# A change to a kernel

A Trainium2 kernel in raw Bass. Each change is traced through the code before it is run; then its result is given, and at the end why.

## The inputs

From the reference program:

~~~python
D_MODEL = 1024
BATCH = 1
SEQ = 512
DEPTH = 1
D_MIX = D_MODEL
HEAD_DIM = 64
NSA_HEADS = 8
NSA_KV_HEADS = 2
NSA_GROUP = NSA_HEADS // NSA_KV_HEADS
RWKV_HEADS = 8
D_NSA = NSA_HEADS * HEAD_DIM
D_RWKV = RWKV_HEADS * HEAD_DIM
D_KV = NSA_KV_HEADS * HEAD_DIM
CMP_LEN = 32
CMP_STRIDE = 16
CMP_HIDDEN = 128
SEL_LEN = 64
SEL_TOPN = 16
WINDOW = 512
Q_CHUNK = 64
RANK_W = 64
RANK_A = 64
RANK_G = 128
D_RWKV_IN = 3 * D_RWKV + RANK_W + RANK_A + RANK_G
RWKV_SIZES = (D_RWKV, D_RWKV, D_RWKV, RANK_W, RANK_A, RANK_G)
COL_SIZES = (D_NSA, D_KV, D_KV, D_KV, D_KV, D_KV, D_KV, 3 * NSA_HEADS, D_RWKV_IN)
D_IN = D_NSA + 6 * D_KV + 3 * NSA_HEADS + D_RWKV_IN
PEER_HEADS = 8
PEER_N_KEYS = 128
PEER_N_EXPERTS = PEER_N_KEYS * PEER_N_KEYS
PEER_D_QUERY = 256
PEER_TOPK = 16
PEER_CHUNK = 128
EPS = 1e-6
GN_EPS = 64e-5
kernel_name = 'hymba_nsa_rwkv7_peer_block'
~~~

The reference program's inputs, by name, type and shape:

~~~text
x: float32 [1, 512, 1024]
norm_mix_g: float32 [1, 1024]
w_in: float32 [1, 1024, 3096]
cmp_k_pe: float32 [1, 32, 64]
cmp_k_w1: float32 [1, 2048, 128]
cmp_k_w2: float32 [1, 128, 64]
cmp_v_pe: float32 [1, 32, 64]
cmp_v_w1: float32 [1, 2048, 128]
cmp_v_w2: float32 [1, 128, 64]
rwkv_mu: float32 [1, 1792]
rwkv_w0: float32 [1, 512]
rwkv_w2: float32 [1, 64, 512]
rwkv_a0: float32 [1, 512]
rwkv_a2: float32 [1, 64, 512]
rwkv_g2: float32 [1, 128, 512]
rwkv_k_k: float32 [1, 512]
rwkv_k_a: float32 [1, 512]
rwkv_r_k: float32 [1, 8, 64]
rwkv_ln_w: float32 [1, 8, 64]
rwkv_ln_b: float32 [1, 8, 64]
w_out: float32 [1, 1024, 1024]
norm_ffn_g: float32 [1, 1024]
peer_w_q: float32 [1, 1024, 2048]
peer_sub_keys: float32 [1, 8, 2, 128, 128]
peer_u: float32 [1, 16384, 1024]
peer_v: float32 [1, 16384, 1024]
norm_final_g: float32 [1024]
~~~

## The kernel

This version passes the check below. Parts that the changes do not touch are left out, as marked.

~~~python
from contextlib import ExitStack
import concourse.bass as bass
from concourse import mybir
ALU = mybir.AluOpType
ACT = mybir.ActivationFunctionType
F32 = mybir.dt.float32
U32 = mybir.dt.uint32
AX = mybir.AxisListType.X
P = 128
T = 512
NT = T // P
D = 1024
DC = D // P
HD = 64
NH = 8
EPS = 1e-6
# ... lines 17 to 31 left out
class Space:
    def __init__(self, whole, at, end):
        self.whole, self.at, self.end = whole, at, end
    def take(self, *shape):
        n = 1
        for s in shape:
            n *= s
        assert self.at + n <= self.end, (self.at, n, self.end)
        v = self.whole[:, self.at:self.at + n]
        self.at += n
        if len(shape) == 2:
            v = v.rearrange("p (a b) -> p a b", b=shape[1])
        elif len(shape) == 3:
            v = v.rearrange("p (a b c) -> p a b c", b=shape[1], c=shape[2])
        elif len(shape) == 4:
            v = v.rearrange("p (a b c d) -> p a b c d", b=shape[1], c=shape[2], d=shape[3])
        return v
# ... lines 49 to 52 left out
class Steps:
    def __init__(self, sem, names):
        self.sem, self.names, self.k = sem, list(names), 0
        self.place = {n: j + 1 for j, n in enumerate(self.names)}
        assert len(self.place) == len(self.names)
    def done(self, ins, name):
        assert self.names[self.k] == name, (self.names[self.k], name)
        self.k += 1
        ins.then_inc(self.sem, 1)
    def await_(self, eng, name, i=0):
        eng.wait_ge(self.sem, i * len(self.names) + self.place[name] + 1)
    def await_last_run(self, eng, i):
        eng.wait_ge(self.sem, i * len(self.names) + 1)
def project(nc, K):
    sb, ps, sem = K.sb, K.ps, K.sem
    mem = Space(sb, K.F0, K.NW)
    K.attn = mem.take(CR, TP)
    K.tok = mem.take(NT, NTOK)
    K.F1 = mem.at
    K.LATE = K.NW - CMP_L * P - CMP_L - 3 * HD
    late = Space(sb, K.LATE, K.NW)
    mem.end = late.at
    K.w1 = late.take(2, CMP_L // 2, P)
    K.pe_t = late.take(2, CMP_L // 2)
    K.w2k = late.take(2, HD)
    K.w2v = late.take(HD)
    K.w1_in, K.pe_in, K.w2_in = sem("w1_in"), sem("pe_in"), sem("w2_in")
    xt = mem.take(NT, D)
    hT = mem.take(DC, T)
    ring = mem.take(2, DC, P)
    wtok = mem.take(DC, NTOK)
    junk = mem.take(D)
    ms = K.stat[:, 0, 0:NT]
    rstd = K.stat[:, 1, 0:NT]
    x_in = [sem(f"x_in{t}") for t in range(NT)]
# ... lines 88 to 90 left out
    squares, eps_added, rooted, inverted = sem("squares"), sem("eps_added"), sem("rooted"), sem("inverted")
    h_scaled, h_turned, hT_kept = sem("h_scaled"), sem("h_turned"), sem("hT_kept")
# ... lines 93 to 95 left out
    K.small_in, K.const_set = small_in, const_set
    with nc.Block() as block:
        @block.sync
        def _(sp):
            for t in range(NT):
                sp.dma_start(xt[:, t, :], K.x[:, t, :]).then_inc(x_in[t], 16)
            sp.dma_start(K.vec, K.vecs).then_inc(small_in, 16)
            with sp.Fori(0, NCH // 2) as i:
                for s in range(2):
                    sp.wait_ge(chunk_out[s], i + 1)
                    sp.dma_start(ring[:, s, :, :].rearrange("p c n -> p (c n)"),
                                 K.w_ch[2 * i + s]).then_inc(w_in[s], 16)
            sp.wait_ge(small_in, 16)
            sp.wait_ge(lora_in, 48)
        @block.gpsimd
        def _(pool):
# ... lines 112 to 116 left out
            def cut(v, pattern, base, cm, fill=0.0, op=ALU.is_ge):
# ... lines 118 to 159 left out
        def _(dve):
            dve.sem_inc(chunk_kept[1], 1)
            for t in range(NT):
# ... lines 163 to 165 left out
                nc.vector.tensor_tensor_reduce(out=junk, in0=xt[:, t, :], in1=xt[:, t, :], scale=1.0,
                                               scalar=0.0, op0=ALU.mult, op1=ALU.add,
                                               accum_out=ms[:, t:t + 1]).then_inc(squares, 1)
# ... lines 169 to 177 left out
            for n in range(8):
                t, c0 = n // 2, 4 * (n % 2)
# ... lines 180 to 194 left out
        def _(act):
            act.sem_inc(chunk_kept[0], 1)
            act.wait_ge(eps_added, 1)
            nc.scalar.activation(rstd, ms, ACT.Sqrt).then_inc(rooted, 1)
            act.dma_start(wtok.rearrange("p c n -> p (c n)"), K.w_tok).then_inc(wtok_in, 16)
            act.dma_start(K.lw[0:64, :], K.lora_w).then_inc(lora_in, 16)
            act.dma_start(K.lw[64:128, :], K.lora_a).then_inc(lora_in, 16)
            act.dma_start(K.lg, K.lora_g).then_inc(lora_in, 16)
            for kv, (w, pe) in enumerate(((K.w1_k, K.pe_k), (K.w1_v, K.pe_v))):
                act.dma_start(K.pe_t[:, kv, :], pe).then_inc(K.pe_in, 16)
                act.dma_start(K.w1[:, kv, :, :].rearrange("p l n -> p (l n)"), w).then_inc(K.w1_in, 16)
            for r in range(2):
                act.dma_start(K.w2k[:, r, :], K.w2_k).then_inc(K.w2_in, 16)
            act.dma_start(K.w2v, K.w2_v).then_inc(K.w2_in, 16)
            with act.Fori(0, NCH // 2) as i:
                act.wait_ge(chunk_out[0], i + 2)
                nc.scalar.copy(K.chunk(2 * i), ps[:, 0, :]).then_inc(chunk_kept[0], 1)
            act.wait_ge(tok_kept, NT)
            g = K.tok[:, :, GL:NTOK]
            nc.scalar.activation(g, g, ACT.Tanh, scale=0.5).then_inc(gate_tanh, 1)
        @block.tensor
        def _(pe):
# ... lines 217 to 219 left out
            for n in range(8):
                t, c0 = n // 2, 4 * (n % 2)
# ... lines 222 to 227 left out
                mm.then_inc(h_turned, 1)
            pe.wait_ge(hT_kept, 8)
# ... lines 230 to 243 left out
def attend(nc, K):
    ps, sem = K.ps, K.sem
    mem = Space(K.sb, K.F1, K.LATE)
# ... lines 247 to 274 left out
        sem(n) for n in ("prob_kept", "prob_turned", "probT_kept", "pv_out", "pv_kept"))
    sum_floored, sum_inverted, coef_kept = sem("sum_floored"), sem("sum_inverted"), sem("coef_kept")
    y_out, yT_kept = sem("y_turned"), sem("yT_kept")
    TASKS = [(hp, t, br) for hp in range(2) for t in range(NT) for br in range(3)]
    N = len(TASKS)
# ... lines 280 to 283 left out
    with nc.Block() as block:
        @block.sync
        def _(sp):
            for b, c in enumerate((CKC, CVC)):
                for g in range(2):
                    for half in range(2):
                        sp.dma_start(src[half * HD:(half + 1) * HD, b, g, :],
                                     K.attn[g * HD:(g + 1) * HD, c, 1:TP]).then_inc(src_in, 16)
            for b, c in enumerate((CKS, CKW)):
                for g in range(2):
                    for half in range(2):
                        sp.dma_start(kdup[half * HD:(half + 1) * HD, b, g, :],
                                     K.attn[g * HD:(g + 1) * HD, c, 1:TP]).then_inc(kdup_in, 16)
            sp.wait_ge(kdup_in, 16 * 8)
        @block.gpsimd
        def _(pool):
            pool.wait_ge(kdup_in, 16 * 8)
            pool.wait_ge(cmp_kept, 2)
            with pool.Fori(0, 2) as g:
                after(pool, pv_out, g * 2 * N - 1)
                nc.gpsimd.tensor_copy(k_g, kdup[:, :, g, :]).then_inc(group_set, 1)
                nc.gpsimd.tensor_copy(kc_g, kcmp[:, g, :]).then_inc(group_set, 1)
                for b, c in enumerate((VS, VW)):
                    nc.gpsimd.tensor_copy(v_g[:, b, :, :], K.tok[:, :, bass.ds(c + g * HD, HD)]).then_inc(group_set, 1)
                nc.gpsimd.tensor_copy(vc_g[0:32, :], vcmp[0:32, g, :]).then_inc(group_set, 1)
        @block.tensor
        def _(pe):
            for s in (score_out, turned, pv_out):
                pe.sem_inc(s, BUF)
            pe.sem_inc(y_out, 1)
# ... lines 314 to 328 left out
            with pe.Fori(0, 2) as g, pe.Fori(0, 2) as r:
                p = g * 2 + r
                done = p * N
                def scores(n):
                    hp, t, br = TASKS[n]
                    half = slice(hp * HD, (hp + 1) * HD)
                    if n == 0:
                        pe.wait_ge(q_set, p + 1)
                        pe.wait_ge(group_set, g * 5 + 5)
                    after(pe, score_kept, done + n - 2)
                    keys = kc_g[half, :] if br == 0 else k_g[half, br - 1, 0:width(t, br)]
                    pe.matmul(ps[:, n % 2, 0:width(t, br)], q_p[half, t * P:(t + 1) * P], keys,
                              start=True, stop=True).then_inc(score_out, 1)
# ... lines 342 to 378 left out
                mm.then_inc(y_out, 1)
        @block.vector
        def _(dve):
            for s in (score_kept, max_kept, nmax_kept, sum_floored, sum_inverted, coef_kept, pv_kept):
                dve.sem_inc(s, BUF)
            dve.sem_inc(yT_kept, 1)
# ... lines 385 to 388 left out
            for kv in range(2):
                for odd in range(2):
                    h = slice(odd * HD, (odd + 1) * HD)
                    for a in range(2):
                        pe_l = spread(pe_t[h, kv, 8 * a:8 * a + 8], CMP_N)
                        for g in range(2):
                            tokens = src[h, kv, g, 16 * a:16 * a + 16 * CMP_N].rearrange(
                                "p (n b o) -> p b o n", b=8, o=2)[:, :, odd, :]
                            nc.vector.tensor_tensor(win[h, kv, 8 * a:8 * a + 8, g, 0:CMP_N], tokens, pe_l,
                                                    ALU.add).then_inc(win_set, 1)
# ... lines 399 to 401 left out
            nc.vector.tensor_tensor(hid2, hid, hid, ALU.mult).then_inc(gelu_dve, 1)
            dve.wait_ge(gelu_dve, 2)
            nc.vector.tensor_scalar(hid2, hid2, GELU_A, 1.0, ALU.mult, ALU.add).then_inc(gelu_dve, 1)
            dve.wait_ge(gelu_dve, 3)
            nc.vector.tensor_tensor(hid3, hid2, hid, ALU.mult).then_inc(gelu_dve, 1)
            dve.wait_ge(gelu_act, 2)
            nc.vector.scalar_tensor_tensor(out=hid2.rearrange("p a b -> p (a b)"),
                                           in0=hid3.rearrange("p a b -> p (a b)"), scalar=1.0,
                                           in1=hid.rearrange("p a b -> p (a b)"),
                                           op0=ALU.add, op1=ALU.mult).then_inc(gelu_dve, 1)
# ... lines 412 to 415 left out
            with dve.Fori(0, 4) as p:
                done = p * N
                def bias(n):
# ... lines 419 to 423 left out
                    nc.vector.scalar_tensor_tensor(out=score[:, n % BUF, 0:w], in0=dist,
                                                   scalar=slope_p[:, hp:hp + 1], in1=ps[:, n % 2, 0:w],
                                                   op0=ALU.mult, op1=ALU.add).then_inc(score_kept, 1)
# ... lines 427 to 431 left out
                def minus_greatest(n):
                    after(dve, max_kept, done + n)
                    nc.vector.tensor_scalar(nmax[:, n % BUF, :], top_s[:, n % BUF, :], FLOOR, -1.0,
                                            ALU.max, ALU.mult).then_inc(nmax_kept, 1)
# ... lines 436 to 439 left out
                def invert_sum(n):
                    after(dve, sum_floored, done + n)
                    nc.vector.reciprocal(inv[:, n % BUF, :], total[:, n % BUF, :]).then_inc(sum_inverted, 1)
                def gate_over_sum(n):
# ... lines 444 to 446 left out
                    nc.vector.tensor_tensor(coef[:, n % BUF, :], inv[:, n % BUF, :], gate_p[:, t, k:k + 1],
                                            ALU.mult).then_inc(coef_kept, 1)
                def add_branch(n):
# ... lines 450 to 454 left out
                    if br == 0:
                        if n == 0:
                            dve.wait_ge(y_out, p + 1)
# ... lines 458 to 464 left out
                nc.vector.tensor_scalar(q_p, K.attn[:, CQ + p, 1:TP], HD ** -0.5, None,
                                        ALU.mult).then_inc(q_set, 1)
# ... lines 467 to 487 left out
                dve.wait_ge(y_out, p + 2)
                nc.vector.tensor_copy(K.yT[:, p, :], ps[:, 6, :]).then_inc(yT_kept, 1)
        @block.scalar
        def _(act):
            act.wait_ge(gelu_dve, 4)
            nc.scalar.activation(hid3, hid3, ACT.Tanh, scale=GELU_B).then_inc(gelu_act, 1)
            act.wait_ge(gelu_act, 1)
            nc.scalar.mul(hid, hid, 0.5).then_inc(gelu_act, 1)
            for s in (prob_kept, turned_kept):
                act.sem_inc(s, BUF)
            with act.Fori(0, 4) as p:
                done = p * N
                def exps(n):
# ... lines 501 to 506 left out
                    nc.scalar.activation(prob[:, b, 0:w], score[:, b, 0:w], ACT.Exp, bias=nmax[:, b, :],
                                         accum_out=total[:, b, :]).then_inc(prob_kept, 1)
                def keep_turned(n):
# ... lines 510 to 513 left out
                    nc.scalar.copy(probT[0:rows, n % 2, 0:w], ps[0:rows, 2 + n % 2, 0:w]).then_inc(turned_kept, 1)
# ... lines 515 to 521 left out
def recur(nc, K):
    ps, sem = K.ps, K.sem
    mem = Space(K.sb, K.F0, K.NW)
    K.w_out_sb = mem.take(8, D)
# ... lines 526 to 534 left out
    S = mem.take(4, HD)
# ... lines 536 to 546 left out
    flat = lambda z: z.rearrange("p a b -> p (a b)")
    bank = lambda b: ps[:, b, :].rearrange("p (a b) -> p a b", b=P)
    wout_in = sem("wout_in")
    K.wout_in = wout_in
# ... lines 551 to 553 left out
    Df = Steps(sem("front_dve_step"), ["sg", "zw", "ld", "za", "a", "kk0", "kk_sq", "scan0", "scan1", "scan2", "scan3",
                                       "lam_rel", "lam_prev", "a1", "norm_floor", "norm_inv", "kk", "k"])
    Af = Steps(sem("front_act_step"), ["xw", "sg", "ld", "a", "norm", "em", "em_exp", "gr", "gi", "gp"])
    Gf = Steps(sem("front_pool_step"), ["diff", "mixed_in", "m"])
    Pf = Steps(sem("front_pe_step"), ["zw", "za", "norm"])
    Dc = Steps(sem("core_dve_step"),
# ... lines 560 to 564 left out
    Ac = Steps(sem("core_act_step"),
# ... lines 566 to 569 left out
    Gc = Steps(sem("core_pool_step"), [f"off{l}{g}" for g in GR for l in LV])
    Pc = Steps(sem("core_pe_step"),
# ... lines 572 to 576 left out
    Dt = Steps(sem("tail_dve_step"), ["oc", "o_sq", "var", "std_inv", "on", "ow", "ob", "o_bonus", "y"])
    At = Steps(sem("tail_act_step"), ["std"])
    Pt = Steps(sem("tail_pe_step"), ["mean", "var"])
# ... lines 580 to 592 left out
    READ = {"zw": (Df, "zw"), "za": (Df, "za"), "zg": (Ac, "zg"), "norm": (Af, "norm"),
            "bonus": (Dc, "bonus"), "b_tok": (Ac, "b_tok"), "k_tok": (Ac, "k_tok"), "v_tok": (Ac, "v_tok"),
            "o": (Ac, "o"), "S": (Dc, "S_add"), "mean": (Dt, "oc"), "var": (Dt, "var")}
# ... lines 596 to 611 left out
    with nc.Block() as block:
        @block.sync
        def _(sp):
            sp.dma_start(flat(K.w_out_sb), K.w_out).then_inc(wout_in, 16)
            sp.wait_ge(wout_in, 16)
        @block.gpsimd
        def _(pool):
            for steps in (Gf, Gc):
                pool.sem_inc(steps.sem, 1)
            tt = nc.gpsimd.tensor_tensor
            def front(j):
                Gf.k = 0
                Gf.await_last_run(pool, j)
                pool.sem_inc(waited, 1)
# ... lines 626 to 633 left out
                pool.sem_inc(waited, 1)
                Gf.done(tt(m, diff, now, ALU.add), "m")
            def core(i, with_tail, with_front):
# ... lines 637 to 642 left out
                if with_front:
                    Gc.await_last_run(pool, i + 1)
# ... lines 645 to 648 left out
        def _(dve):
            vt = nc.vector
            tt, ts, stt = vt.tensor_tensor, vt.tensor_scalar, vt.scalar_tensor_tensor
            mul, add = ALU.mult, ALU.add
            dve.sem_inc(Df.sem, 1)
            dve.sem_inc(Dt.sem, 1)
            vt.memset(flat(S), 0.0).then_inc(Dc.sem, 1)
            def front(j, piece=None):
                for p in range(5) if piece is None else (piece,):
                    if p == 0:
                        Df.k = 0
                        Df.await_last_run(dve, j)
# ... lines 661 to 695 left out
            def tail(j, piece=None):
                for p in range(4) if piece is None else (piece,):
                    if p == 0:
                        Dt.k = 0
                        Dt.await_last_run(dve, j)
# ... lines 701 to 722 left out
            def core(i, with_tail, with_front):
# ... lines 724 to 750 left out
                Dc.await_last_run(dve, i)
                Df.await_last_run(dve, i + 1)
                Af.await_last_run(dve, i + 1)
                Pc.await_last_run(dve, i)
# ... lines 755 to 776 left out
                if with_tail:
                    tail(i - 1, 3)
                    Dt.await_last_run(dve, i)
# ... lines 780 to 803 left out
        def _(act):
            f, copy = nc.scalar.activation, nc.scalar.copy
            for steps in (Af, Ac, At):
                act.sem_inc(steps.sem, 1)
# ... lines 808 to 836 left out
            def core(i, with_tail, with_front):
# ... lines 838 to 855 left out
                if with_tail:
                    Dt.await_last_run(act, i)
# ... lines 858 to 873 left out
                if with_tail:
                    Dt.await_last_run(act, i)
# ... lines 876 to 878 left out
        def _(pe):
            for steps in (Pf, Pc, Pt):
                pe.sem_inc(steps.sem, 1)
# ... lines 882 to 918 left out
            def core(i, with_tail, with_front):
                Pc.k = 0
                held.clear()
                Dc.await_last_run(pe, i)
                Ac.await_last_run(pe, i)
                Df.await_last_run(pe, i + 1)
                Af.await_last_run(pe, i + 1)
                Pc.await_last_run(pe, i)
# ... lines 927 to 1025 left out
                free("o", i)
                for g in GR:
                    h = slice(g * HD, (g + 1) * HD)
                    for c in range(4):
                        dst = ps[h, 3, c * P:(c + 1) * P]
                        pe.matmul(dst, v_tok[:, c, h], RkT[g][:, c, :], start=True, stop=False)
                        pe.matmul(dst, SA[g][:, c, :], RbT[g][:, c, :], start=False, stop=False)
# ... lines 1033 to 1115 stand in the diff
    pos = mem.take(16).bitcast(U32)
    pos_a = mem.take(16).bitcast(U32)
    pos_b = mem.take(16).bitcast(U32)
# ... lines 1119 to 1125 stand in the diff
    key_val, key_idx = mem.take(2, NT, 16), mem.take(2, NT, 16)
# ... lines 1127 to 1140 stand in the diff
                + ["index"])
    R = Steps(sem("route_step"), ["cand", "best", "pos", "cut", "best2", "pos2", "row", "col", "hit_a",
                                  "val_a", "i_a", "hit_b", "val_b", "i_b"])
    G = Steps(sem("gelu_step"), ["sq", "poly", "arg", "sum_inv", "gate", "half", "wt"])
    with nc.Block() as block:
        @block.sync
# ... lines 1147 to 1161 stand in the diff
        def _(pool):
            with pool.Fori(0, N // 2) as i:
                for par in range(2):
                    n = 2 * i + par
                    pool.wait_ge(idx_set, n + 1)
                    for k in range(16):
                        pool.wait_ge(u_used, n * 16 + k + 1)
                        pool.sem_inc(waited, 1)
# ... lines 1170 to 1189 stand in the diff
                mm.then_inc(q_out, 1)
            def scores(h, s):
                m = 2 * h + s
                pe.wait_ge(q_kept, m + 3)
                pe.wait_ge(s_kept, m + 1)
                for t in range(NT):
                    mm = pe.matmul(ps[:, 6 + s, t * P:(t + 1) * P], q_sb[:, t * P:(t + 1) * P],
                                   ring[:, s, DC, :], start=True, stop=True)
                mm.then_inc(s_out, 1)
            def add_rows(n, par):
                pe.wait_ge(y_kept, n + 1)
                for k in range(16):
                    pe.wait_ge(diag_set, n * 16 + k + 1)
# ... lines 1203 to 1226 stand in the diff
            def exps(n, par):
                act.wait_ge(best_neg, n + 1)
                nc.scalar.activation(ex[:, par, :], best[:, par, :], ACT.Exp, bias=nbest[:, par, :],
# ... lines 1230 to 1239 stand in the diff
                        exps(n + 1, 1 - par)
                    G.await_(act, "arg", n)
                    nc.scalar.activation(z2[:, par, :], z2[:, par, :], ACT.Tanh, scale=GELU_B).then_inc(tanh_kept, 1)
                    G.await_(act, "wt", n)
                    for k in range(16):
                        act.wait_ge(v_used, n * 16 + k + 13)
                        nc.scalar.activation(diag[:, k % 4, :], K.ident, ACT.Copy,
# ... lines 1247 to 1261 stand in the diff
            dve.sem_inc(u_used, 16)
# ... lines 1263 to 1273 stand in the diff
                val, num = key_val[:, s, :, :], key_num[:, s, :, :]
# ... lines 1275 to 1294 stand in the diff
                R.k = 0
                b = best[:, par, :]
                def w_(name):
                    R.await_(dve, name, n)
                R.await_last_run(dve, n)
                R.done(v.tensor_tensor(cand, spread(key_val[:, 0, t, :], 16),
                                       over(key_val[:, 1, t, :], 16), ALU.add), "cand")
                w_("cand")
                dve.sem_inc(waited, 1)
                R.done(v.max(b[:, 0:8], flat(cand)), "best")
                w_("best")
                dve.sem_inc(waited, 1)
                R.done(v.max_index(pos[:, 0:8], b[:, 0:8], flat(cand)), "pos")
                R.done(v.match_replace(flat(cand2), b[:, 0:8], flat(cand), -3.0e38), "cut")
                w_("cut")
                dve.sem_inc(waited, 1)
                R.done(v.max(b[:, 8:16], flat(cand2)), "best2")
                w_("best2")
                dve.sem_inc(waited, 1)
                R.done(v.max_index(pos[:, 8:16], b[:, 8:16], flat(cand2)), "pos2")
# ... lines 1315 to 1317 left out
                for s, hit, p_, i_, side in (("a", hit_a, pos_a, i_a, 0), ("b", hit_b, pos_b, i_b, 1)):
# ... lines 1319 to 1321 left out
                    R.done(v.tensor_tensor(hit, hit, over(key_idx[:, side, t, :], 16), ALU.mult), "val_" + s)
                    w_("val_" + s)
                    R.done(v.tensor_reduce(i_, hit, AX, ALU.add), "i_" + s)
                v.tensor_scalar(nbest[:, par, :], b[:, 0:1], -1.0, None, ALU.mult).then_inc(best_neg, 1)
            def number(n, par, first=False):
                R.await_(dve, "i_b", n)
                if not first:
                    dve.wait_ge(v_used, n * 16)
                v.scalar_tensor_tensor(out=idx[:, par, :], in0=i_a, scalar=128.0, in1=i_b, op0=ALU.mult,
                                       op1=ALU.add).then_inc(idx_set, 1)
            def dots(n, t):
                G.k = 0
                par = t % 2
                for k in range(16):
                    dve.wait_ge(u_in[k], n * 16 + 16)
                    v.tensor_tensor_reduce(out=u[:, k, :], in0=u[:, k, :], in1=K.h2[:, t, :], scale=1.0, scalar=0.0,
                                           op0=ALU.mult, op1=ALU.add,
                                           accum_out=z[:, par, k:k + 1]).then_inc(u_used, 1)
                dve.wait_ge(u_used, n * 16 + 32)
                zz, z_ = z2[:, par, :], z[:, par, :]
                G.done(v.tensor_tensor(zz, z_, z_, ALU.mult), "sq")
                G.await_(dve, "sq", n)
                G.done(v.tensor_scalar(zz, zz, GELU_A, 1.0, ALU.mult, ALU.add), "poly")
                G.await_(dve, "poly", n)
                G.done(v.tensor_tensor(zz, zz, z_, ALU.mult), "arg")
                dve.wait_ge(exp_kept, n + 1)
                G.done(v.reciprocal(ex_sum[:, par, :], ex_sum[:, par, :]), "sum_inv")
                G.await_(dve, "sum_inv", n)
                G.done(v.tensor_scalar(gate[:, par, :], ex[:, par, :], ex_sum[:, par, :], 0.5, ALU.mult, ALU.mult), "gate")
                dve.wait_ge(tanh_kept, n + 1)
                G.done(v.scalar_tensor_tensor(out=zz, in0=zz, scalar=1.0, in1=z_, op0=ALU.add, op1=ALU.mult), "half")
                G.await_(dve, "half", n)
                G.done(v.tensor_tensor(wt[:, par, :], zz, gate[:, par, :], ALU.mult), "wt")
            def add_up(n, t):
                par = t % 2
                dve.wait_ge(v_used, n * 16 + 32)
# ... lines 1358 to 1409 stand in the diff
        def sem(name):
            return ctx.enter_context(nc.semaphore(name))
        K = Shared()
        K.sem = sem
        K.x, K.vecs, K.w_ch, K.w_tok = x, vecs, w_ch, w_tok
        K.pe_k, K.pe_v, K.w1_k, K.w1_v, K.w2_k, K.w2_v = pe_k, pe_v, w1_k, w1_v, w2_k, w2_v
        K.lora_w, K.lora_a, K.lora_g = lora_w, lora_a, lora_g
        K.w_out, K.g_ffn, K.wq_sk = w_out, g_ffn, wq_sk
        K.peer_u, K.peer_v, K.g_fin, K.out = peer_u, peer_v, g_fin, out
        K.NW = 52900
        K.sb = sb = ctx.enter_context(nc.sbuf_tensor("sb", [P, K.NW], F32))
        K.ps = ctx.enter_context(nc.psum_tensor("ps", [P, 8, 512], F32))
        keep = Space(sb, 0, K.NW)
        K.ident = keep.take(P)
        K.iota16 = keep.take(16)
        K.stat = keep.take(4, 8)
        K.LOW = keep.at
        K.head_sum = keep.take(P)
        K.m_d = keep.take(P)
        K.m_dt = keep.take(P)
        K.m_off = [keep.take(P) for _ in range(3)]
        K.m_after = keep.take(P)
        K.m_from = keep.take(P)
        K.ones = keep.take(P)
        K.slopes = keep.take(NH)
        K.vec = keep.take(NVEC)
        K.ndist = keep.take(T)
        K.ndcmp = keep.take(NT, 32)
        K.lw = keep.take(T)
        K.lg = keep.take(T)
        K.yT = keep.take(8, T)
        K.prw = keep.take(NRW, TP)
        K.F0 = keep.at
        both = sb[:, K.F0 - NRW * TP:K.F0 + CR * TP].rearrange("p (c t) -> p c t", t=TP)
        def chunk(n):
            return both[:, n, 1:TP]
        K.chunk = chunk
        K.TOP = K.NW - 3 * NT * D
        top = Space(sb, K.TOP, K.NW)
        K.x1 = top.take(NT, D)
        K.h2 = top.take(NT, D)
        K.h2T = top.take(DC, T)
# ... lines 1452 to 1458 stand in the diff
    import numpy as np
    def cols(w, n):
        return np.ascontiguousarray(w.reshape(DC, P, n, P).transpose(2, 1, 0, 3)).reshape(n, P, DC * P)
    def chan(v):
        return v.reshape(-1, P).T
    def pairs(w):
# ... lines 1465 to 1472 left out
    return {
        "x": np.ascontiguousarray(i["x"][0].reshape(NT, P, D).transpose(1, 0, 2)),
# ... lines 1475 to 1479 left out
        "w_tok": np.ascontiguousarray(tok.reshape(DC, P, NTOK).transpose(1, 0, 2)).reshape(P, DC * NTOK),
# ... lines 1481 to 1505 left out
~~~

## The check

Each version is built for the chip and then run in the instruction-level simulator with its race detector on. The run must end, and the outputs must be finite and agree with the reference within bounds. A version can fail by a data race, a semaphore race, a deadlock, NaN or inf, wrong values, a read of memory that it has not written, or a refusal by the build. The simulator fills memory that was never written with NaN and refuses most reads of bytes that still belong to an earlier tile.

## Change 1, to the kernel above

~~~diff
--- before.py
+++ after.py
@@ -1033,83 +1033,17 @@
                         mm = pe.matmul(dst, Sh[h, c, :], rT[h, c, :], start=False, stop=True)
                 Pc.done(mm, "o")
             tiles(pe, front, core, tail)
-def mix(nc, K):
-    ps, sem = K.ps, K.sem
-    mem = Space(K.sb, K.F0 + 8 * D, K.TOP)
-    g_row = mem.take(D)
-    junk = mem.take(D)
-    ms, rstd = K.stat[:, 0, 0:NT], K.stat[:, 1, 0:NT]
-    x_in, g_in = sem("x_again"), sem("g_ffn_in")
-    y_out, x_added, sq_kept, eps_kept, rooted, inverted = (
-        sem(n) for n in ("mixed_out", "x_added", "sq2_kept", "eps2_kept", "rooted2", "inverted2"))
-    h_kept, h_turned = sem("h2_kept"), sem("h2_turned")
-    hT_kept = [sem("h2T_kept_act"), sem("h2T_kept_dve")]
-    with nc.Block() as block:
-        @block.sync
-        def _(sp):
-            sp.dma_start(K.x1.rearrange("p t d -> p (t d)"), K.x.rearrange("p t d -> p (t d)")).then_inc(x_in, 16)
-            sp.dma_start(g_row, K.g_ffn.to_broadcast([P, D])).then_inc(g_in, 16)
-            sp.wait_ge(g_in, 16)
-        @block.tensor
-        def _(pe):
-            pe.wait_ge(K.wout_in, 16)
-            for n in range(2 * NT):
-                t, half = n // 2, n % 2
-                for c in range(8):
-                    mm = pe.matmul(ps[:, n, :], K.yT[:, c, t * P:(t + 1) * P],
-                                   K.w_out_sb[:, c, half * 512:(half + 1) * 512],
-                                   start=(c == 0), stop=(c == 7))
-                mm.then_inc(y_out, 1)
-            for n in range(2 * NT):
-                t, c0 = n // 2, 4 * (n % 2)
-                pe.wait_ge(h_kept, t + 1)
-                for c in range(4):
-                    mm = pe.transpose(ps[:, n, c * P:(c + 1) * P], K.h2[:, t, (c0 + c) * P:(c0 + c + 1) * P],
-                                      K.ident)
-                mm.then_inc(h_turned, 1)
-        @block.scalar
-        def _(act):
-            for t in range(NT):
-                act.wait_ge(eps_kept, t + 1)
-                nc.scalar.activation(rstd[:, t:t + 1], ms[:, t:t + 1], ACT.Sqrt).then_inc(rooted, 1)
-            for n in range(0, 2 * NT, 2):
-                act.wait_ge(h_turned, n + 1)
-                nc.scalar.copy(K.h2T[:, 0:4, (n // 2) * P:(n // 2 + 1) * P],
-                               ps[:, n, :].rearrange("p (c t) -> p c t", c=4)).then_inc(hT_kept[0], 1)
-            act.wait_ge(hT_kept[0], NT)
-        @block.vector
-        def _(dve):
-            v = nc.vector
-            dve.wait_ge(x_in, 16)
-            dve.wait_ge(g_in, 16)
-            for t in range(NT):
-                x = K.x1[:, t, :]
-                dve.wait_ge(y_out, 2 * t + 2)
-                v.tensor_tensor(x, ps[:, 2 * t:2 * t + 2, :].rearrange("p a b -> p (a b)"), x,
-                                ALU.add).then_inc(x_added, 1)
-                dve.wait_ge(x_added, t + 1)
-                if t:
-                    dve.wait_ge(sq_kept, t)
-                v.tensor_tensor_reduce(out=junk, in0=x, in1=x, scale=1.0, scalar=0.0, op0=ALU.mult,
-                                       op1=ALU.add, accum_out=ms[:, t:t + 1]).then_inc(sq_kept, 1)
-                dve.wait_ge(sq_kept, t + 1)
-                v.tensor_scalar(ms[:, t:t + 1], ms[:, t:t + 1], 1.0 / D, EPS, ALU.mult,
-                                ALU.add).then_inc(eps_kept, 1)
-                dve.wait_ge(rooted, t + 1)
-                v.reciprocal(rstd[:, t:t + 1], rstd[:, t:t + 1]).then_inc(inverted, 1)
-                dve.wait_ge(inverted, t + 1)
-                v.scalar_tensor_tensor(out=K.h2[:, t, :], in0=x, scalar=rstd[:, t:t + 1], in1=g_row,
-                                       op0=ALU.mult, op1=ALU.mult).then_inc(h_kept, 1)
-            for n in range(1, 2 * NT, 2):
-                dve.wait_ge(h_turned, n + 1)
-                v.tensor_copy(K.h2T[:, 4:8, (n // 2) * P:(n // 2 + 1) * P],
-                              ps[:, n, :].rearrange("p (c t) -> p c t", c=4)).then_inc(hT_kept[1], 1)
-            dve.wait_ge(hT_kept[1], NT)
 def experts(nc, K):
     ps, sem = K.ps, K.sem
-    mem = Space(K.sb, K.LOW, K.TOP)
-    u = mem.take(16, D)
-    w = mem.take(16, D)
+    low = Space(K.sb, K.LOW, K.F0)
+    w = [low.take(D) for _ in range(7)]
+    mem = Space(K.sb, low.at, K.F0)
+    high = Space(K.sb, K.F0, K.TOP)
+    w += [high.take(D) for _ in range(8)]
+    u = high.take(16, D)
+    w += [high.take(D)]
+    diag = high.take(4, P)
+    junk, g_ffn = w[0], w[1]
     g_row = mem.take(D)
     cand, cand2, hit_a, hit_b = (mem.take(16, 16) for _ in range(4))
     best, z, z2, ex, gate, wt = (mem.take(2, 16) for _ in range(6))
@@ -1119,7 +1053,6 @@
     i_a, i_b = mem.take(16), mem.take(16)
     idx = mem.take(2, 16).bitcast(U32)
     nbest, ex_sum = mem.take(2, 1), mem.take(2, 1)
-    diag = mem.take(4, P)
     flat = lambda a: a.rearrange("p a b -> p (a b)")
     ring = mem.take(2, DC + 1, P)
     q_sb, sc, sc2 = mem.take(T), mem.take(NT, P), mem.take(NT, P)
@@ -1127,14 +1060,24 @@
     key_num = mem.take(2, NT, 16).bitcast(U32)
     N = NT * NH
     ms, rstd = K.stat[:, 0, 0:NT], K.stat[:, 1, 0:NT]
+    ms3, rstd3 = K.stat[:, 2, 0:NT], K.stat[:, 3, 0:NT]
+    spent = flat(ring[:, 0, 0:DC, :])
+    assert DC * P == D
+    S0 = [(4, 256), (5, 0), (5, 256), (6, 0)]
+    x_in, g_ffn_in = sem("x_again"), sem("g_ffn_in")
+    y_out, x_added, sq_kept, eps_kept, rooted, inverted = (
+        sem(n) for n in ("mixed_out", "x_added", "sq2_kept", "eps2_kept", "rooted2", "inverted2"))
+    h_kept, h_turned, hT_kept = sem("h2_kept"), sem("h2_turned"), sem("h2T_kept")
+    first = Steps(sem("first_key_step"), [f"{n}{s}" for n in ("max", "idx", "cut", "max2", "idx2") for s in range(2)]
+                  + ["index"])
     u_in = [sem(f"u_in{k}") for k in range(16)]
     v_in = [sem(f"v_in{k}") for k in range(16)]
     g_in = sem("g_fin_in")
     u_used, v_used, diag_set, idx_set = sem("u_used"), sem("v_used"), sem("diag_set"), sem("idx_set")
     best_neg, exp_kept, tanh_kept, y_kept = sem("best_negated"), sem("exp_kept"), sem("tanh_kept"), sem("y_kept")
-    final = sem("final_step")
+    final = [sem(f"final_step{t}") for t in range(NT)]
     waited = sem("waited2")
-    rooted, out_done = sem("rooted3"), sem("out_done")
+    rooted3, out_done = sem("rooted3"), sem("out_done")
     wq_in = [sem("wq_in0"), sem("wq_in1")]
     q_out, q_kept, s_out, s_kept = sem("query_out"), sem("query_kept"), sem("key_score_out"), sem("key_score_kept")
     top = Steps(sem("top_key_step"), [f"{n}{t}" for n in ("max", "idx", "cut", "max2", "idx2") for t in range(NT)]
@@ -1147,15 +1090,19 @@
         def _(sp):
             def load(h):
                 for s in range(2):
-                    sp.wait_ge(s_out, 2 * h + s + 1)
+                    if not isinstance(h, int):
+                        sp.wait_ge(s_out, 2 * h + s + 1)
                     sp.dma_start(ring[:, s, :, :].rearrange("p c n -> p (c n)"),
                                  K.wq_sk[2 * h + s]).then_inc(wq_in[s], 16)
+            sp.dma_start(K.x1.rearrange("p t d -> p (t d)"), K.x.rearrange("p t d -> p (t d)")).then_inc(x_in, 16)
+            sp.dma_start(g_ffn, K.g_ffn.to_broadcast([P, D])).then_inc(g_ffn_in, 16)
             load(0)
+            sp.dma_start(g_row, K.g_fin.to_broadcast([P, D])).then_inc(g_in, 16)
+            sp.wait_ge(s_out, NT)
             with sp.Fori(0, NH - 1) as h:
                 load(h + 1)
-            sp.dma_start(g_row, K.g_fin.to_broadcast([P, D])).then_inc(g_in, 16)
             for t in range(NT):
-                sp.wait_ge(final, 3 * NT + t + 1)
+                sp.wait_ge(final[t], 4)
                 sp.dma_start(K.out[:, t, :], K.x1[:, t, :]).then_inc(out_done, 16)
             sp.wait_ge(out_done, 16 * NT)
         @block.gpsimd
@@ -1170,20 +1117,54 @@
                         pool.indirect_dma_start(
                             u[:, k, :], None, K.peer_u,
                             bass.IndirectOffsetOnAxis(ap=idx[:, par, k:k + 1], axis=0)).then_inc(u_in[k], 16)
+                    pool.wait_ge(y_out, 2 * NT)
+                    pool.wait_ge(h_kept, NT)
                     for k in range(16):
                         pool.wait_ge(v_used, n * 16 + k + 1)
                         pool.sem_inc(waited, 1)
                         pool.indirect_dma_start(
-                            w[:, k, :], None, K.peer_v,
+                            w[k], None, K.peer_v,
                             bass.IndirectOffsetOnAxis(ap=idx[:, par, k:k + 1], axis=0)).then_inc(v_in[k], 16)
         @block.tensor
         def _(pe):
             pe.sem_inc(v_used, 16)
-            pe.sem_inc(s_out, 2)
+            def mixed(n):
+                t, half = n // 2, n % 2
+                if n >= 4:
+                    pe.wait_ge(x_added, t - 1)
+                for c in range(8):
+                    mm = pe.matmul(ps[:, n % 4, :], K.yT[:, c, t * P:(t + 1) * P],
+                                   K.w_out_sb[:, c, half * 512:(half + 1) * 512],
+                                   start=(c == 0), stop=(c == 7))
+                mm.then_inc(y_out, 1)
+            def first_scores(t):
+                pe.wait_ge(h_kept, t + 1)
+                for half in range(2):
+                    if t:
+                        pe.wait_ge(hT_kept, 2 * t - 1 + half)
+                    for c in range(4):
+                        at = (4 * half + c) * P
+                        mm = pe.transpose(ps[:, 6 + half, c * P:(c + 1) * P], K.h2[:, t, at:at + P], K.ident)
+                    mm.then_inc(h_turned, 1)
+                pe.wait_ge(hT_kept, 2 * t + 2)
+                if t:
+                    pe.wait_ge(q_kept, t)
+                for s in range(2):
+                    pe.wait_ge(wq_in[s], 16)
+                    for c in range(DC):
+                        mm = pe.matmul(ps[:, 4, s * P:(s + 1) * P], ring[:, s, c, :], K.h2T[:, c, t * P:(t + 1) * P],
+                                       start=(c == 0), stop=(c == DC - 1))
+                mm.then_inc(q_out, 1)
+                pe.wait_ge(q_kept, t + 1)
+                b, at = S0[t]
+                for s in range(2):
+                    mm = pe.matmul(ps[:, b, at + s * P:at + (s + 1) * P], q_sb[:, s * P:(s + 1) * P],
+                                   ring[:, s, DC, :], start=True, stop=True)
+                mm.then_inc(s_out, 1)
             def queries(h, s):
                 m = 2 * h + s
                 pe.wait_ge(wq_in[s], 16 * h + 16)
-                pe.wait_ge(q_kept, m + 1)
+                pe.wait_ge(q_kept, m + 2)
                 for c in range(DC):
                     mm = pe.matmul(ps[:, 4 + s, :], ring[:, s, c, :], K.h2T[:, c, :],
                                    start=(c == 0), stop=(c == DC - 1))
@@ -1203,24 +1184,35 @@
                     pe.wait_ge(v_in[k], n * 16 + 16)
                     for half in range(2):
                         mm = pe.matmul(ps[:, 2 * par + half, :], diag[:, k % 4, :],
-                                       w[:, k, half * 512:(half + 1) * 512],
+                                       w[k][:, half * 512:(half + 1) * 512],
                                        start=(k == 0), stop=(k == 15))
                     mm.then_inc(v_used, 1)
-            def head(h, last=False):
+            def head(h, first_one=False, last=False):
                 for t in range(NT):
                     if not last and t == 0:
+                        if first_one:
+                            pe.wait_ge(s_kept, 1)
                         queries(h + 1, 0)
                     if not last and t == 1:
+                        if first_one:
+                            pe.wait_ge(s_kept, NT)
                         scores(h + 1, 0)
                         queries(h + 1, 1)
                     if not last and t == 2:
                         scores(h + 1, 1)
                     add_rows(NT * h + t, t % 2)
-            for s in range(2):
-                queries(0, s)
-                scores(0, s)
-            with pe.Fori(0, NH - 1) as h:
-                head(h)
+            pe.wait_ge(K.wout_in, 16)
+            for n in range(3):
+                mixed(n)
+            first_scores(0)
+            for n in range(3, 2 * NT):
+                mixed(n)
+            for t in range(1, NT):
+                first_scores(t)
+            pe.wait_ge(x_added, NT)
+            head(0, first_one=True)
+            with pe.Fori(0, NH - 2) as i:
+                head(i + 1)
             head(NH - 1, last=True)
         @block.scalar
         def _(act):
@@ -1230,10 +1222,10 @@
                                      accum_out=ex_sum[:, par, :]).then_inc(exp_kept, 1)
             def keep_queries(h, s):
                 m = 2 * h + s
-                act.wait_ge(q_out, m + 1)
+                act.wait_ge(q_out, m + 3)
                 act.wait_ge(s_out, m + 2)
                 nc.scalar.copy(q_sb, ps[:, 4 + s, :]).then_inc(q_kept, 1)
-            def head(h, last=False):
+            def head(h, first_one=False, last=False):
                 for t in range(NT):
                     n, par = NT * h + t, t % 2
                     if not (last and t == NT - 1):
@@ -1247,15 +1239,35 @@
                                              scale=wt[:, par, k:k + 1]).then_inc(diag_set, 1)
                     if not last and t < 2:
                         keep_queries(h + 1, t)
-            act.sem_inc(q_kept, 2)
-            for s in range(2):
-                keep_queries(0, s)
+                    if last and t:
+                        final_root(t - 1)
+            def root(t):
+                act.wait_ge(eps_kept, t + 1)
+                nc.scalar.activation(rstd[:, t:t + 1], ms[:, t:t + 1], ACT.Sqrt).then_inc(rooted, 1)
+            def final_root(t):
+                act.wait_ge(final[t], 2)
+                nc.scalar.activation(rstd3[:, t:t + 1], ms3[:, t:t + 1], ACT.Sqrt).then_inc(rooted3, 1)
+            def keep_first(t):
+                for half in range(2):
+                    act.wait_ge(h_turned, 2 * t + half + 1)
+                    nc.scalar.copy(K.h2T[:, 4 * half:4 * half + 4, t * P:(t + 1) * P],
+                                   ps[:, 6 + half, :].rearrange("p (c t) -> p c t", c=4)).then_inc(hT_kept, 1)
+                act.wait_ge(q_out, t + 1)
+                if t:
+                    act.wait_ge(s_out, t)
+                nc.scalar.copy(q_sb[:, 0:2 * P], ps[:, 4, 0:2 * P]).then_inc(q_kept, 1)
+            root(0)
+            keep_first(0)
+            for t in range(1, NT):
+                root(t)
+            for t in range(1, NT):
+                keep_first(t)
             exps(0, 0)
-            with act.Fori(0, NH - 1) as h:
-                head(h)
+            head(0, first_one=True)
+            with act.Fori(0, NH - 2) as i:
+                head(i + 1)
             head(NH - 1, last=True)
-            act.wait_ge(final, 2 * NT)
-            nc.scalar.activation(rstd, ms, ACT.Sqrt).then_inc(rooted, 1)
+            final_root(NT - 1)
         @block.vector
         def _(dve):
             v = nc.vector
@@ -1263,11 +1275,55 @@
             dve.sem_inc(R.sem, 1)
             dve.sem_inc(G.sem, 1)
             dve.sem_inc(top.sem, 1)
-            dve.sem_inc(s_kept, 2)
+            dve.sem_inc(first.sem, 1)
+            dve.sem_inc(y_kept, 2)
+            def mixed(t):
+                x = K.x1[:, t, :]
+                dve.wait_ge(y_out, 2 * t + 2)
+                b = 2 * (t % 2)
+                v.tensor_tensor(x, flat(ps[:, b:b + 2, :]), x, ALU.add).then_inc(x_added, 1)
+                dve.wait_ge(x_added, t + 1)
+                if t:
+                    dve.wait_ge(sq_kept, t)
+                v.tensor_tensor_reduce(out=junk, in0=x, in1=x, scale=1.0, scalar=0.0, op0=ALU.mult,
+                                       op1=ALU.add, accum_out=ms[:, t:t + 1]).then_inc(sq_kept, 1)
+                dve.wait_ge(sq_kept, t + 1)
+                v.tensor_scalar(ms[:, t:t + 1], ms[:, t:t + 1], 1.0 / D, EPS, ALU.mult,
+                                ALU.add).then_inc(eps_kept, 1)
+                dve.wait_ge(rooted, t + 1)
+                v.reciprocal(rstd[:, t:t + 1], rstd[:, t:t + 1]).then_inc(inverted, 1)
+                dve.wait_ge(inverted, t + 1)
+                v.scalar_tensor_tensor(out=K.h2[:, t, :], in0=x, scalar=rstd[:, t:t + 1], in1=g_ffn,
+                                       op0=ALU.mult, op1=ALU.mult).then_inc(h_kept, 1)
+            def first_keys(t):
+                first.k = 0
+                dve.wait_ge(s_out, t + 1)
+                first.await_last_run(dve, t)
+                b, at = S0[t]
+                v.tensor_copy(flat(sc[:, 0:2, :]), ps[:, b, at:at + 2 * P]).then_inc(s_kept, 1)
+                dve.wait_ge(s_kept, t + 1)
+                val, num = key_val[:, :, t, :], key_num[:, :, t, :]
+                for s in range(2):
+                    first.done(v.max(val[:, s, 0:8], sc[:, s, :]), f"max{s}")
+                for s in range(2):
+                    first.await_(dve, f"max{s}", t)
+                    first.done(v.max_index(num[:, s, 0:8], val[:, s, 0:8], sc[:, s, :]), f"idx{s}")
+                for s in range(2):
+                    first.done(v.match_replace(sc2[:, s, :], val[:, s, 0:8], sc[:, s, :], -3.0e38), f"cut{s}")
+                for s in range(2):
+                    first.await_(dve, f"cut{s}", t)
+                    first.done(v.max(val[:, s, 8:16], sc2[:, s, :]), f"max2{s}")
+                for s in range(2):
+                    first.await_(dve, f"max2{s}", t)
+                    first.done(v.max_index(num[:, s, 8:16], val[:, s, 8:16], sc2[:, s, :]), f"idx2{s}")
+                first.await_(dve, "idx21", t)
+                first.done(v.tensor_copy(key_idx[:, :, t, :], num), "index")
+                first.await_(dve, "index", t)
             def best_keys(h, s):
                 m = 2 * h + s
                 top.k = 0
                 dve.wait_ge(s_out, m + 3)
+                top.await_last_run(dve, m - 2)
                 v.tensor_copy(flat(sc), ps[:, 6 + s, :]).then_inc(s_kept, 1)
                 dve.wait_ge(s_kept, m + 3)
                 dve.sem_inc(waited, 1)
@@ -1275,20 +1331,20 @@
                 for t in range(NT):
                     top.done(v.max(val[:, t, 0:8], sc[:, t, :]), f"max{t}")
                 for t in range(NT):
-                    top.await_(dve, f"max{t}", m)
+                    top.await_(dve, f"max{t}", m - 2)
                     dve.sem_inc(waited, 1)
                     top.done(v.max_index(num[:, t, 0:8], val[:, t, 0:8], sc[:, t, :]), f"idx{t}")
                 for t in range(NT):
                     top.done(v.match_replace(sc2[:, t, :], val[:, t, 0:8], sc[:, t, :], -3.0e38), f"cut{t}")
                 for t in range(NT):
-                    top.await_(dve, f"cut{t}", m)
+                    top.await_(dve, f"cut{t}", m - 2)
                     dve.sem_inc(waited, 1)
                     top.done(v.max(val[:, t, 8:16], sc2[:, t, :]), f"max2{t}")
                 for t in range(NT):
-                    top.await_(dve, f"max2{t}", m)
+                    top.await_(dve, f"max2{t}", m - 2)
                     dve.sem_inc(waited, 1)
                     top.done(v.max_index(num[:, t, 8:16], val[:, t, 8:16], sc2[:, t, :]), f"idx2{t}")
-                top.await_(dve, f"idx2{NT - 1}", m)
+                top.await_(dve, f"idx2{NT - 1}", m - 2)
                 top.done(v.tensor_copy(key_idx[:, s, :, :], num), "index")
             def route(n, t):
                 par = t % 2
@@ -1358,52 +1414,68 @@
                 dve.wait_ge(y_kept, n + 2)
                 x = K.x1[:, t, :]
                 v.tensor_tensor(x, flat(ps[:, 2 * par:2 * par + 2, :]), x, ALU.add).then_inc(y_kept, 1)
-            def head(h, last=False):
+            def finish(t, part):
+                x = K.x1[:, t, :]
+                if part == 0:
+                    dve.wait_ge(y_kept, N - NT + t + 3)
+                    v.tensor_tensor_reduce(out=spent, in0=x, in1=x, scale=1.0, scalar=0.0, op0=ALU.mult,
+                                           op1=ALU.add, accum_out=ms3[:, t:t + 1]).then_inc(final[t], 1)
+                    dve.wait_ge(final[t], 1)
+                    v.tensor_scalar(ms3[:, t:t + 1], ms3[:, t:t + 1], 1.0 / D, EPS, ALU.mult,
+                                    ALU.add).then_inc(final[t], 1)
+                else:
+                    dve.wait_ge(rooted3, t + 1)
+                    v.reciprocal(rstd3[:, t:t + 1], rstd3[:, t:t + 1]).then_inc(final[t], 1)
+                    dve.wait_ge(final[t], 3)
+                    v.scalar_tensor_tensor(out=x, in0=x, scalar=rstd3[:, t:t + 1], in1=g_row,
+                                           op0=ALU.mult, op1=ALU.mult).then_inc(final[t], 1)
+            def head(h, first_one=False, last=False):
                 for t in range(NT):
                     n = NT * h + t
                     dots(n, t)
-                    if not (last and t == NT - 1):
+                    if not (last and t == NT - 1) and not (first_one and t == 0):
                         number(n + 1, (t + 1) % 2)
-                    add_up(n - 1, (t - 1) % NT)
-                    if last and t >= NT - 2:
-                        continue
+                    if not (first_one and t == 0):
+                        add_up(n - 1, (t - 1) % NT)
+                    if last:
+                        if t:
+                            finish(t - 1, 0)
+                        if t > 1:
+                            finish(t - 2, 1)
+                        if t >= NT - 2:
+                            continue
                     dve.wait_ge(idx_set, n + 2)
                     if t == 2:
                         best_keys(h + 1, 1)
-                        top.await_(dve, "index", 2 * h + 3)
+                        top.await_(dve, "index", 2 * h + 1)
                         dve.sem_inc(waited, 1)
+                    if first_one and t < 2:
+                        first_keys(t + 2)
                     route(n + 2, (t + 2) % NT)
                     if t == 1 and not last:
                         R.await_(dve, "i_b", n + 2)
                         best_keys(h + 1, 0)
-            v.memset(ps[:, 2:4, :], 0.0).then_inc(y_kept, 1)
-            for s in range(2):
-                best_keys(0, s)
-            top.await_(dve, "index", 1)
-            route(0, 0)
-            number(0, 0, first=True)
+            dve.wait_ge(x_in, 16)
+            dve.wait_ge(g_ffn_in, 16)
+            for t in range(NT):
+                mixed(t)
+                if t == 0:
+                    first_keys(0)
+                    route(0, 0)
+                    number(0, 0, first=True)
+            first_keys(1)
             dve.wait_ge(idx_set, 1)
             route(1, 1)
-            with dve.Fori(0, NH - 1) as h:
-                head(h)
+            number(1, 1, first=True)
+            head(0, first_one=True)
+            with dve.Fori(0, NH - 2) as i:
+                head(i + 1)
+            dve.wait_ge(g_in, 16)
             head(NH - 1, last=True)
             add_up(N - 1, NT - 1)
-            dve.wait_ge(y_kept, N + 2)
-            dve.wait_ge(g_in, 16)
-            for t in range(NT):
-                x = K.x1[:, t, :]
-                v.tensor_tensor_reduce(out=u[:, t, :], in0=x, in1=x, scale=1.0, scalar=0.0, op0=ALU.mult,
-                                       op1=ALU.add, accum_out=ms[:, t:t + 1]).then_inc(final, 1)
-            dve.wait_ge(final, NT)
-            for t in range(NT):
-                v.tensor_scalar(ms[:, t:t + 1], ms[:, t:t + 1], 1.0 / D, EPS, ALU.mult, ALU.add).then_inc(final, 1)
-            dve.wait_ge(rooted, 1)
-            for t in range(NT):
-                v.reciprocal(rstd[:, t:t + 1], rstd[:, t:t + 1]).then_inc(final, 1)
-            for t in range(NT):
-                dve.wait_ge(final, 3 * NT)
-                v.scalar_tensor_tensor(out=K.x1[:, t, :], in0=K.x1[:, t, :], scalar=rstd[:, t:t + 1], in1=g_row,
-                                       op0=ALU.mult, op1=ALU.mult).then_inc(final, 1)
+            finish(NT - 1, 0)
+            finish(NT - 2, 1)
+            finish(NT - 1, 1)
 def block_kernel(nc, x, vecs, w_ch, w_tok, pe_k, pe_v, w1_k, w1_v, w2_k, w2_v, lora_w, lora_a,
                  lora_g, w_out, g_ffn, wq_sk, peer_u, peer_v, g_fin, out):
     with ExitStack() as ctx:
@@ -1452,7 +1524,6 @@
         project(nc, K)
         attend(nc, K)
         recur(nc, K)
-        mix(nc, K)
         experts(nc, K)
 _F32 = "float32"
 def layouts(i):
~~~

### Trace

1. Hunks in order.
- `mix` is deleted: its block, 12 semaphores, banks 0-7 and the end-of-block join.
- `experts` memory: `w` becomes 16 pieces (7 from `K.LOW`, 8 from `K.F0`, 1 after `u`); `u` and `diag` go high; `junk`, `g_ffn` alias `w[0]`, `w[1]`.
- New names: `ms3`, `rstd3`, `spent` (ring slot 0), `S0` (banks 4, 5, 6), `first`, four `final` semaphores.
- SP: x, `g_ffn` and `g_row` loads; `load(0)` without waits; `s_out` >= 4 before the loop.
- Pool: `y_out` 8 and `h_kept` 4 before the V gathers.
- PE: `mixed`, `first_scores`, changed `queries` wait, `head(0)` peeled.
- ACT: `root`, `keep_first`, `final_root`.
- DVE: `mixed`, `first_keys`, `finish`, peeled head; the PSUM memset is gone.

2. Space. In `mem`: 1024 + 1024 + 192 + 48 + 32 + 32 + 4 + 2304 + 512 + 1024 + 256 + 128 = 6580 words. LOW to F0, taking NRW = 14 (1792/128) and TP = 513: 1152 + 8 + NVEC + 512 + 128 + 1024 + 4096 + 7182 = 14102 + NVEC. After 7168 words of `w`, 6934 + NVEC remain, enough. High needs 8192 + 16384 + 1024 + 512 = 26112. F0 = 176 + 14102 + NVEC, TOP = 40612, so 26334 - NVEC is free. This fits while NVEC <= 222. NVEC's line is left out, so no refusal is established; the per-channel vectors of these sizes would need only some tens of columns.

3. Do early writes hit `yT` or `w_out_sb`? `yT` occupies LOW+2824+NVEC to LOW+6920+NVEC. `junk` and `g_ffn` end at LOW+2048, below it. `mem` starts at LOW+7168, above it for NVEC <= 248. `w_out_sb` is F0 to F0+8192, exactly `w[7]` to `w[14]`; `u` starts at F0+8192. The early U gather and `diag` avoid it. V gathers overwrite `yT`, `w_out_sb`, `junk` and `g_ffn`, but `pool.wait_ge(y_out, 2 * NT)` and `pool.wait_ge(h_kept, NT)` cover every reader.

4. Mixed output banks. `mixed(4)` has t = 2, writes bank 0 and waits `x_added` 1, DVE's read of banks 0-1. n = 6 waits 2. DVE reads `b = 2 * (t % 2)`, matching. Order: PE does n = 0..2, `first_scores(0)`, then n = 3. DVE `mixed(0)` needs from PE only `y_out` 2, so `h_kept` 1 arrives; `first_keys(0)` gets `s_out` 1; `mixed(1)` gets `y_out` 4. ACT does root 0, `keep_first(0)`, roots 1-3, then `keep_first(1..3)`. No cycle. `pe.wait_ge(x_added, NT)` guards banks 0-3 before `add_rows`.

5. First scores. Transposes at t = 1 wait `hT_kept` 1 and 2, the previous reads of banks 6 and 7. Query products use bank 4 columns 0-255, with `q_kept` t before overwriting. Bank 4 columns 256-511 hold scores 0: could DVE's copy meet the t = 1 queries in bank 4? `first_scores(1)` waits `h_kept` 2, which DVE issues after `dve.wait_ge(s_kept, t + 1)` in `first_keys(0)`. Closed.

6. Bank 5: scores 1 at column 0, scores 2 at 256. DVE `first_keys(1)` copies columns 0-255; PE `first_scores(2)` writes 256-511 and waits only on `h_kept`, `hT_kept`, `q_kept` and `wq_in`. ACT's `keep_first(2)` waits `s_out` 2, not `s_kept`. So no semaphore orders this read with this write; bytes are disjoint but the bank is one. The Trainium skill's PSUM page makes simultaneous access by two engines to one bank and quadrant a collision, even at disjoint columns. Can they coincide? `keep_first(1)` comes after root 3, when DVE has only a reciprocal and one 1024-wide product left. ACT then makes two 512-wide copies, PE 16 query matmuls, ACT another copy and PE two scores before `s_out` 2. DVE is waiting by then and copies at once. PE must still pass eight transposes with two ACT copies, 16 matmuls and an ACT copy before touching bank 5. Overlap in time is remote; a detector demanding order per bank would object. This stays a risk.

7. Other uses of those banks: `queries(1,0)` waits `s_kept` 1 for bank 4. Before `scores(1,0)` in bank 6 and `queries(1,1)` in bank 5, `pe.wait_ge(s_kept, NT)` covers all four copies. DVE reaches `first_keys(3)` after `dots(1)` and `add_up(0)`, which need only `add_rows(0)`, so the wait is satisfiable.

8. Counts. `s_out`, `q_out` and `q_kept` each reach 4 from the first phase. For m = 2: queries wait `q_kept` 4; `keep_queries` waits `q_out` 5 and `s_out` 4; scores wait `q_kept` 5; `best_keys` waits `s_out` 5 and `s_kept` 5 after its copy. For m = 3, queries wait 5, already required by the preceding scores. Middle, h = 4, s = 0: m = 8, `best_keys` waits 11 = 4 + 7, the seventh later score. SP's `load(1)` waits 3 and 4 after the explicit 4; `load(2)` waits 5, 6; `load(7)` waits 15, 16. `top` uses run m - 2, and the index wait `2 * h + 1` is m = 2h + 3 less 2.

9. Does anything read stale same-engine data? `first_keys` waits for max, cut and max2 before their readers, and `index` at the end; `await_last_run` frees `sc`. Its last run ends before `best_keys(1,0)`. `dots(0)` reads `h2` of t = 0: DVE passed `s_out` 1, which PE gave after `h_kept` 1. `first_keys(1)`, (2), (3) give the same chain for tiles 1-3, before `dots(1)`, (2), (3) and before any `add_up` of that tile.

10. Routing prologue. `route(1,1)` follows `idx_set` 1, so `i_a`, `i_b` are free. `number(1,1,first=True)` writes unused parity 1. In head 0, t = 0 skips `number` and `add_up(-1)`; `idx_set` 2 holds; `first_keys(2)` precedes `route(2,2)`. `best` parity 0 was read by ACT, awaited through `exp_kept` 1 in `dots(0)`. At t = 1 `number(2,0)` waits `v_used` 32. `y_kept` starts at 2, `add_up(0)` waits 2 and makes 3; the zeroed banks are no longer read.

11. Tail. `finish(0,0)` waits `y_kept` 31, and `add_up(28)` makes 28 + 3. `spent` overwrites ring slot 0 after `s_out` 17 was seen by `best_keys(7,0)`. ACT's `final_root(0)` is after its t = 1 diagonals and needs `final[0]` 2, given in DVE's t = 1. DVE's `finish(0,1)` is in t = 2 after `dots(30)`, whose tanh follows that root. Tile 3: after `add_up(31,3)`, y_kept = 34, matching 28 + 3 + 3. Each `final[t]` ends at 4, SP's wait. Seven loads finish before those stores.

12. Weighing. Counts, buffer lifetimes and engine order close. The riskiest new overlap in memory, V gathers over `yT` and `w_out_sb`, is closed by `pool.wait_ge(y_out, 2 * NT)`. The remaining doubt is bank 5 in step 6, unordered but well separated in time, and the unseen NVEC. The forecast is a pass, with a bank conflict as the likeliest failure.

Verdict before the run: it passes the check (chance of passing: 77 in 100).

### Result

The version failed with a data race.

~~~text
PsumBankConflict: PSUM bank conflict (core 0): PE WRITE(ps) and the earlier DVE READ(ps) both use PSUM bank 5, partitions 0-31, and nothing orders them: the earlier instruction is DVE instruction #1072 and engine PE is only synchronized with DVE instructions through #1069.
Prior Instruction I-6578 : DVE TensorCopy wait:S[first_key_step]>=12 out=[dt.float32@sb_set+12516:[[52900, 128], [1, 256]]] in=[dt.float32@ps_set+2560:[[4096, 128], [1, 256]]]  update:S[key_score_kept]++1
Current Instruction I-4721 :  PE Matmult wait:S[query_kept]>=3 out=[dt.float32@ps_set+2816:[[4096, 128], [1, 128]]] in=[dt.float32@sb_set+10724:[[52900, 128], [1, 128]], dt.float32@sb_set+12004:[[52900, 128], [1, 128]]] start_tensor_calc=True stop_tensor_calc=True tile_size=(128, 128) tile_position=(0, 0) 
~~~

## Trying a fix

Step 6 found this fault. DVE TensorCopy I-6578 reads ps_set+2560, scores 1 in bank 5; Matmult I-4721, after `query_kept` 3, writes scores 2 at ps_set+2816. The repair must order that matmul after `key_score_kept` 2; no other printed bank pair lacks such an order.

~~~diff
--- before.py
+++ after.py
@@ -1157,4 +1157,6 @@
                 mm.then_inc(q_out, 1)
                 pe.wait_ge(q_kept, t + 1)
+                if t == 2:
+                    pe.wait_ge(s_kept, 2)
                 b, at = S0[t]
                 for s in range(2):
~~~

`s_kept` 2 comes from `first_keys(1)`, whose copy needs only `s_out` 2 and DVE's finished `mixed` calls, all earlier than this wait, so no cycle arises. No count changes, and the wait orders the read of scores 1 before the write of scores 2. Scores 3 go to bank 6, already behind `hT_kept` 8. The remaining risk is a fault later in the peeled heads or the tail that this stop hid. Chance of passing: 87 in 100.

The patched version passed the check.

The run confirms that `pe.wait_ge(s_kept, 2)` removes the conflict and brings no deadlock; the patched version was not run on a chip. The patch cures the fault: scores 2, and PE's work after them, now wait for DVE's copy of scores 1. The same wait at the head of `first_scores(2)` would also order them, but would hold back the transposes. The forecast's "needs only `s_out` 2 and DVE's finished `mixed` calls" is false: the copy also waits `first_key_step` 12. DVE's own `first_keys(0)` brings that count, so the argument that no cycle arises still holds.

## Why change 1 failed

The deciding rule is the message's: accesses by two engines to one bank and partitions must be ordered. The Trainium skill's PSUM page says to guard by bank and quadrant, disjoint columns included, but the chip errs only when the accesses coincide. Whether these would coincide on a chip was not tried; the work between them suggests that they would not, but no semaphore ensures it. Before the change, each slot's scores had bank `6 + s` alone, and `pe.wait_ge(s_kept, m + 1)` stood before each write.

The trace in hindsight. Step 6 found the exact pair: "no semaphore orders this read with this write; bytes are disjoint but the bank is one". It then argued that "Overlap in time is remote", and step 12 turned "unordered but well separated in time" into a forecast of a pass. What was assumed without checking is that distance in time counts for a check that looks for order, although step 6 itself noted that "a detector demanding order per bank would object". The waits of `first_scores(2)`, with `s_kept` absent, decide the case.

Step 5's closure of bank 4 holds, through `h_kept` 2 after the wait on `s_kept` 1. Steps 4 and 7 hold too: the patched version passed with their waits unchanged. The open doubt on NVEC did not come true: the kernel was built and reached the simulator.

To carry over. When tiles are packed as column ranges of one PSUM bank, find for each engine's read or write the chain of semaphore waits and program order that covers the other engine's last access to that bank in the same quadrant. If there is none, forecast a conflict, however far apart in time the two seem.
